# A change to a kernel

A Trainium2 kernel in raw Bass. Each change is traced through the code before it is run; then its result is given, and at the end why.

## The inputs

From the reference program:

~~~python
D_MODEL = 1024
BATCH = 1
SEQ = 256
DEPTH = 1
D_RNN = D_MODEL
N_RNN_BLOCKS = 8
RNN_BLOCK = D_RNN // N_RNN_BLOCKS
RNN_CONV_W = 4
LRU_C = 8.0
D_CONF = D_MODEL
CONF_CONV_W = 31
N_GROUPS = 4
EXPERTS_PER_GROUP = 8
N_EXPERTS = N_GROUPS * EXPERTS_PER_GROUP
TOP_K_IN_GROUP = 2
D_EXPERT = 256
RMS_EPS = 1e-6
LN_EPS = 1e-5
SPLITS = (D_RNN, 2 * D_RNN, 2 * D_RNN + D_CONF, 2 * D_RNN + 2 * D_CONF,
          2 * D_RNN + 2 * D_CONF + D_MODEL)
D_IN_PROJ = 2 * D_RNN + 2 * D_CONF + 2 * D_MODEL
kernel_name = "hawk_conformer_hmoe_block"
_drawn_inputs = setup_inputs
def setup_inputs(seed: int = 0) -> dict:
    key = jax.random.key(seed)
    ks = jax.random.split(key, 24)
    f32 = jnp.float32
    L = DEPTH
    def nrm(k, shape, scale):
        return jax.random.normal(k, shape, f32) * scale
    a0 = jax.random.uniform(ks[6], (L, D_RNN), f32, 0.9, 0.999)
    return {
        "x": jax.random.normal(ks[0], (BATCH, SEQ, D_MODEL), f32),
        "g_mix": 1.0 + nrm(ks[1], (L, D_MODEL), 0.01),
        "w_in": nrm(ks[2], (L, D_MODEL, D_IN_PROJ), D_MODEL ** -0.5),
        "rnn_conv_w": nrm(ks[3], (L, RNN_CONV_W, D_RNN), RNN_CONV_W ** -0.5),
        "rnn_conv_b": nrm(ks[4], (L, D_RNN), 0.01),
        "lru_w_r": nrm(ks[5], (L, N_RNN_BLOCKS, RNN_BLOCK, RNN_BLOCK), RNN_BLOCK ** -0.5),
        "lru_b_r": nrm(ks[7], (L, N_RNN_BLOCKS, RNN_BLOCK), 0.01),
        "lru_w_i": nrm(ks[8], (L, N_RNN_BLOCKS, RNN_BLOCK, RNN_BLOCK), RNN_BLOCK ** -0.5),
        "lru_b_i": nrm(ks[9], (L, N_RNN_BLOCKS, RNN_BLOCK), 0.01),
        "lru_a_param": jnp.log(a0) - jnp.log1p(-a0),
        "w_rnn_out": nrm(ks[10], (L, D_RNN, D_MODEL), D_RNN ** -0.5),
        "conf_conv_w": nrm(ks[11], (L, CONF_CONV_W, D_CONF), CONF_CONV_W ** -0.5),
        "conf_conv_b": nrm(ks[12], (L, D_CONF), 0.01),
        "conf_ln_g": 1.0 + nrm(ks[13], (L, D_CONF), 0.01),
        "conf_ln_b": nrm(ks[14], (L, D_CONF), 0.01),
        "w_conf_out": nrm(ks[15], (L, D_CONF, D_MODEL), D_CONF ** -0.5),
        "w_out": nrm(ks[16], (L, D_MODEL, D_MODEL), D_MODEL ** -0.5),
        "g_ffn": 1.0 + nrm(ks[17], (L, D_MODEL), 0.01),
        "w_group_router": nrm(ks[18], (L, D_MODEL, N_GROUPS), D_MODEL ** -0.5),
        "b_group_router": nrm(ks[19], (L, N_GROUPS), 0.01),
        "w_expert_router": nrm(ks[20], (L, D_MODEL, N_EXPERTS), D_MODEL ** -0.5),
        "b_expert_router": nrm(ks[21], (L, N_EXPERTS), 0.01),
        "w_gate": nrm(ks[22], (L, N_EXPERTS, D_MODEL, D_EXPERT), D_MODEL ** -0.5),
        "w_up": nrm(ks[23], (L, N_EXPERTS, D_MODEL, D_EXPERT), D_MODEL ** -0.5),
        "w_down": nrm(jax.random.fold_in(key, 99), (L, N_EXPERTS, D_EXPERT, D_MODEL), D_EXPERT ** -0.5),
        "g_final": 1.0 + nrm(jax.random.fold_in(key, 100), (D_MODEL,), 0.01),
    }
def setup_inputs(seed=0):
    import zlib
    import numpy as np
    out = dict(_drawn_inputs(seed))
    spreads = {}
    factors = {'g_mix': 12.03,
     'rnn_conv_b': 8.801,
     'lru_b_r': 36.98,
     'lru_b_i': 29.551,
     'conf_ln_g': 200.0,
     'conf_ln_b': 200.0,
     'b_group_router': 21.568,
     'b_expert_router': 64.0,
     'g_final': 181.31,
     'conf_conv_b': 8.0,
     'g_ffn': 8.0}
    for name, (base, spread) in spreads.items():
        noise = np.random.default_rng([zlib.crc32(name.encode()), seed]).standard_normal(out[name].shape)
        drawn = base * np.exp(spread * noise) if base else spread * noise
        out[name] = __import__('jax').numpy.asarray(drawn.astype(out[name].dtype))
    for name, factor in factors.items():
        out[name] = (out[name] * factor).astype(out[name].dtype)
    return out
~~~

## The kernel

This version passes the check below. Parts that the changes do not touch are left out, as marked.

~~~python
from contextlib import ExitStack
import concourse.bass as bass
from concourse import mybir
F32 = mybir.dt.float32
F32R = mybir.dt.float32r
BF16 = mybir.dt.bfloat16
I32 = mybir.dt.int32
ALU = mybir.AluOpType
ACT = mybir.ActivationFunctionType
ENG = mybir.EngineType
AX = mybir.AxisListType.X
P = 128
T = 256
TC = T // P
D = 1024
KC = D // P
CONVW = 31
RNNW = 4
LRU_C = 8.0
RMS_EPS = 1e-6
LN_EPS = 1e-5
NG = 4
NE = 32
PER_GROUP = NE // NG
FE = 256
FC = FE // P
SLOTS = 64
QUAD = 4
NQ = NE // QUAD
PANEL = 2048
PN = PANEL // KC
SEG = D // PN
NMIX = 9 * SEG
UNITS = 6
RING = 8
SPAN = 4
LOW = 6
K_RNN, K_GELU, K_GA, K_GB, K_YA, K_YB, K_WOUT = (n * SEG for n in range(2, 9))
SPLIT = [1, 2, 3] + list(range(K_GA, NMIX))
HI_SLOT, MIX_SLOT = SEG, 2 * SEG
R_GMIX, R_RCB, R_RCW, R_BR, R_BI, R_A, R_CCB, R_LNG, R_LNB, R_GFFN, R_CCW = 0, 1, 2, 6, 7, 8, 9, 10, 11, 12, 13
NROW = R_CCW + CONVW
def bcast(ap, axis, n):
    shape = list(ap.shape)
    shape[axis] = n
    return ap.broadcast_to(shape)
def build(nc, x, g_mix, w_in, rnn_conv_w, rnn_conv_b, lru_w_r, lru_b_r, lru_w_i, lru_b_i, lru_a_param,
# ... lines 48 to 52 left out
    def sb(name, shape, dt=F32, where=None):
        return (where or stack).enter_context(nc.sbuf_tensor(name, shape, dt))
    def loop(engine, lo, hi):
        return nc.Fori(lo, hi, engines=(engine,), hint_back_edge=True)
    def sem(name):
        return stack.enter_context(nc.semaphore(name))
    with stack:
# ... lines 60 to 64 left out
        par = sb("par", [P, KC, NROW])
# ... lines 66 to 82 left out
        MIXER = [("bufG", 0), ("cpad", CONVW - 1), ("bufC", 0), ("bufA", RNNW - 1), ("gateA", 0),
                 ("bufB", 0), ("bufD", 0), ("gateB", 0)]
        with ExitStack() as alias:
            bufG, cpad, bufC, bufA, gateA, bufB, bufD, gateB = (
                sb(name, [P, KC, T + pad], F32, alias) for name, pad in MIXER)
        bufG_r, cpad_r, bufC_r, bufA_r, gateA_r, _, _, _ = (
            sb(name + "_r", [P, KC, T + pad], F32R, mixer_mem) for name, pad in MIXER)
        vecs = bufB[0:NROW, 0:4, :].rearrange("p a b -> p (a b)")
        rdiag = bufD[:, 0, :].rearrange("p (t a) -> p t a", t=TC)
        lruw = gateB[:, :, :].rearrange("p (w a) (h j) -> p w (a h) j", w=2, h=2)
        lsc = sb("lsc", [P, 8, KC], F32, mixer_mem)
        cacc = sb("cacc", [P, 2, T], F32, mixer_mem)
# ... lines 95 to 97 left out
        ring_high = sb("ring_high", [P, 2 * (RING - LOW), PANEL], F32, moe_mem)
        with ExitStack() as alias:
            hg = sb("hg", [P, TC, D], F32, alias)
        xslot = sb("xslot", [P, KC, QUAD * SLOTS], F32, moe_mem)
# ... lines 102 to 106 left out
        y_hi = sb("y_hi", [P, D], F32R, moe_mem)
        y_lo = sb("y_lo", [P, D], F32R, moe_mem)
        sgate = sb("sgate", [P, FE], F32, moe_mem)
        hid = sb("hid", [P, FE], F32, moe_mem)
        hidT = sb("hidT", [P, FC, P], F32, moe_mem)
        logit = sb("logit", [P, TC, NG + NE], F32, moe_mem)
        rt = sb("rt", [P, 12, TC, NE], F32, moe_mem)
        mask = sb("mask", [P, TC, NE], BF16, moe_mem)
        comb_hl = sb("comb_hl", [P, TC, NE, 2], F32R, moe_mem)
        rank = sb("rank", [P, TC, NE + QUAD], F32, moe_mem)
        rank_q = sb("rank_q", [QUAD, NQ, T], BF16, moe_mem)
        rankT = sb("rankT", [NE, T], BF16, moe_mem)
        ps = stack.enter_context(nc.psum_tensor("ps", [P, 8, 512], F32))
        x_in = [sem(f"x_in{tc}") for tc in range(TC)]
        vec_in = sem("vec_in")
        lruw_in = sem("lruw_in")
        router_in = sem("router_in")
        gains_in = sem("gains_in")
        mixw_full = [sem(f"mixw_full{i}") for i in range(SEG)]
        ex_full = [sem(f"ex_full{i}") for i in range(RING)]
        out_done = sem("out_done")
        gp_step = sem("gp_step")
        dve_step = sem("dve_step")
        act_step = sem("act_step")
        dve_rdiag = sem("dve_rdiag")
        pe_rstd = sem("pe_rstd")
        dve_rstd = sem("dve_rstd")
        dve_u = sem("dve_u")
        pe_par = sem("pe_par")
        par_ready = sem("par_ready")
        act_ssq = sem("act_ssq")
        dve_var = sem("dve_var")
        act_std = sem("act_std")
        act_whi = sem("act_whi")
        dve_wlo = sem("dve_wlo")
        act_split = sem("act_split")
        dve_split = sem("dve_split")
        act_lexp = sem("act_lexp")
        act_tap = sem("act_tap")
        dve_labs = sem("dve_labs")
        dve_lsc = sem("dve_lsc")
        pe_chunk = sem("pe_chunk")
        act_evac = sem("act_evac")
        dve_conv4 = sem("dve_conv4")
        pe_lru = sem("pe_lru")
        act_lru = sem("act_lru")
        dve_lru = sem("dve_lru")
        dve_cmul = sem("dve_cmul")
        dve_conv = sem("dve_conv")
        pe_sum = sem("pe_sum")
        dve_cent = sem("dve_cent")
        act_sq = sem("act_sq")
        dve_norm = sem("dve_norm")
        act_silu = sem("act_silu")
        dve_yb = sem("dve_yb")
        pe_wout = sem("pe_wout")
        dve_h = sem("dve_h")
        pe_hT = sem("pe_hT")
        act_hT = sem("act_hT")
        dve_gw = sem("dve_gw")
        pe_logit = sem("pe_logit")
        dve_rstd2 = sem("dve_rstd2")
        dve_hg = sem("dve_hg")
        act_hn = sem("act_hn")
        dve_hn = sem("dve_hn")
        dve_route = sem("dve_route")
        act_rexp = sem("act_rexp")
        pe_rank = sem("pe_rank")
        dve_mask = sem("dve_mask")
        dve_rank = sem("dve_rank")
        pe_rankT = sem("pe_rankT")
        dve_comb = sem("dve_comb")
        dve_rankT = sem("dve_rankT")
        rounds_ready = sem("rounds_ready")
        rankq_in = sem("rankq_in")
        pe_scat = sem("pe_scat")
        dve_sel = sem("dve_sel")
        pe_gather = sem("pe_gather")
        act_xslot = sem("act_xslot")
# ... lines 186 to 204 left out
        def rows_by_chunk(w):
            return w.rearrange("(k p) n -> p k n", p=P)
        win_v = rows_by_chunk(w_in[0])
        tail_v = [rows_by_chunk(w[0]) for w in (w_rnn_out, w_conf_out, w_out)]
        SEG_RNN, SEG_GELU, SEG_CVAL, SEG_CGATE, SEG_GA, SEG_GB = range(6)
        C_HALVES = (slice(0, KC // 2), slice(KC // 2, KC))
        def unit(u):
            return ring[:, 2 * u:2 * u + 2, :] if u < LOW else ring_high[:, 2 * (u - LOW):2 * (u - LOW) + 2, :]
        def slot_kn(t, s):
            return t[:, s, :].rearrange("p (k n) -> p k n", k=KC)
# ... lines 215 to 221 left out
        def _(sp):
# ... lines 223 to 226 left out
            def load_unit(g, n):
                pair, part = n % UNITS // 3, n % 3
                dst = unit(n % RING)
                for j in range(2):
# ... lines 231 to 234 left out
                    else:
                        e = g % NQ * QUAD + (2 * pair + j)
                        src = w_down[0, bass.ds(e, 1), :, :].rearrange("a (f p) n -> p (a f) n", p=P)
                        d = dst[:, j, :].rearrange("p (f n) -> p f n", f=FC)
                    sp.dma_start(d, src).then_inc(ex_full[n % RING], 16)
            def place_free(g, n):
                pair, part = (n - RING) % UNITS // 3, (n - RING) % 3
                if part < 2:
                    sp.wait_ge(pe_gu, g * 2 + (pair + 1))
                else:
                    sp.wait_ge(pe_down, g * 2 + (pair + 2))
            order = [(seg, p) for p in range(SEG) for seg in (SEG_CVAL, SEG_CGATE)]
            order += [(seg, p) for seg in (SEG_RNN, SEG_GELU, SEG_GA, SEG_GB, 6, 7, 8) for p in range(SEG)]
            for k in range(NMIX):
                if k >= SEG:
                    sp.wait_ge(pe_chunk, KC + 2 * (k - SEG + 1))
                seg, p = order[k]
                if seg < 6:
                    src = win_v[:, :, seg * D + p * PN: seg * D + (p + 1) * PN]
                else:
                    src = tail_v[seg - 6][:, :, p * PN:(p + 1) * PN]
                sp.dma_start(slot_kn(ring, MIX_SLOT + k % SEG), src).then_inc(mixw_full[k % SEG], 16)
                if k in (K_RNN, K_RNN + SEG // 2):
                    load_unit(0, (k - K_RNN) // 2)
            sp.wait_ge(pe_chunk, KC + 8 * KC)
            sp.wait_ge(dve_yb, 1)
            sp.dma_start(gffn[:, :], bcast(g_ffn, 0, P)).then_inc(gains_in, 16)
# ... lines 262 to 286 left out
        def _(gp):
            n = [0]
            def link(ins):
                n[0] += 1
                ins.then_inc(gp_step, 1)
                gp.wait_ge(gp_step, n[0])
            link(gp.memset(ident[:, :], 0.0))
            link(gp.memset(ones[:, :], 1.0))
# ... lines 295 to 308 left out
            link(gp.tensor_scalar(selT[:, :, :].rearrange("p a (b t) -> p (a b) t", b=TC),
                                  bcast(ones[:, :].rearrange("p (a t) -> p a t", a=1), 1, 2 * TC),
                                  0.0, None, ALU.mult))
            gp.memset(wslot[:, :], 0.0).then_inc(dve_ws, 1)
            gp.wait_ge(dve_ws, 1)
# ... lines 314 to 326 left out
        def _(act):
            for r, v in param_rows[5:]:
                act.dma_start(vecs[r:r + v.shape[0], :], v).then_inc(vec_in, 16)
            def ready(func, n):
                act.activation(stat[:, 16 + n:17 + n], ones[:, 0:1], func)
            act.wait_ge(gp_step, 2)
            ready(ACT.Sqrt, 0)
            for tc in range(TC):
                act.wait_ge(x_in[tc], 16)
                act.activation(gateA[:, 4 * tc:4 * tc + 4, :].rearrange("p a b -> p (a b)"), hres[:, tc, :], ACT.Square,
                               accum_out=stat[:, tc:tc + 1]).then_inc(act_ssq, 1)
            act.wait_ge(dve_var, 1)
            act.activation(stat[:, 4:6], stat[:, 2:4], ACT.Sqrt).then_inc(act_std, 1)
            act.wait_ge(pe_chunk, KC)
            act.wait_ge(par_ready, 1)
            for c in range(KC):
                act.activation(actT[:, c, :], ps[:, c % 4, c // 4 * T:(c // 4 + 1) * T], ACT.Copy,
                               scale=par[:, c, R_GMIX:R_GMIX + 1]).then_inc(act_evac, 1)
            def take_conformer(i):
                for b in range(4):
                    act.wait_ge(pe_chunk, i * 4 + (KC + b + 1))
                    c = bass.ds(i * 2 + b % 2, 1)
                    d = cpad[:, c, CONVW - 1:] if b < 2 else gateA[:, c, :]
                    act.activation(d.rearrange("p a b -> p (a b)"), ps[:, b, 0:T],
                                   ACT.Copy if b < 2 else ACT.Sigmoid).then_inc(act_evac, 1)
            def weight_hi(k):
                act.wait_ge(mixw_full[k % SEG], 16 * (k // SEG + 1))
                act.activation(ring_r[:, HI_SLOT + k % SEG, :], ring[:, MIX_SLOT + k % SEG, :], ACT.Copy
                               ).then_inc(act_whi, 1)
            def take_panel(k, func, dst, before=None):
                for m in (2 * k, 2 * k + 1):
                    c = m % KC
                    act.wait_ge(pe_chunk, KC + m + 1)
                    if before:
                        before(c)
                    act.activation(dst[:, c, 0:T], ps[:, m % 4, 0:T], func).then_inc(act_evac, 1)
            def take_ga(p):
                take_panel(K_GA + p, ACT.Sigmoid, gateA, before=lambda c: act.wait_ge(dve_cmul, c + 1))
            def take_gb(p):
                take_panel(K_GB + p, ACT.Sigmoid, gateB)
            def take_ya(p):
                take_panel(K_YA + p, ACT.Copy, bufD)
            act.wait_ge(dve_u, KC)
            act.activation(u_hi[:, :, :], actT[:, :, :], ACT.Copy).then_inc(act_split, 1)
            for k in SPLIT[:3]:
                weight_hi(k)
            act.wait_ge(dve_labs, 1)
            act.activation(lsc[:, 1, :], lsc[:, 0, :], ACT.Exp, scale=-1.0).then_inc(act_lexp, 1)
            ready(ACT.Sigmoid, 3)
            take_conformer(0)
            with loop(ENG.Activation, 1, SEG) as i:
                take_conformer(i)
            act.wait_ge(gp_step, 6)
            with loop(ENG.Activation, 0, KC // 4) as i:
                for b in range(4):
                    c = bass.ds(i * 4 + b, 1)
                    act.wait_ge(pe_chunk, i * 4 + (3 * KC + b + 1))
                    act.activation(bufA[:, c, RNNW - 1:].rearrange("p a b -> p (a b)"), ps[:, b, 0:T], ACT.Copy
                                   ).then_inc(act_evac, 1)
                    act.wait_ge(act_evac, i * 4 + (3 * KC + b + 1))
                    w, bias = (par[:, c, r:r + 1].rearrange("p a b -> p (a b)") for r in (R_RCW, R_RCB))
                    act.activation(bufB[:, c, :].rearrange("p a b -> p (a b)"),
                                   bufA[:, c, 0:T].rearrange("p a b -> p (a b)"), ACT.Identity,
                                   scale=w, bias=bias).then_inc(act_tap, 1)
            for p in range(SEG):
                if p >= 2:
                    weight_hi(K_GA + p - 2)
                take_panel(K_GELU + p, ACT.Gelu_apprx_tanh, bufG)
            weight_hi(K_GA + 2)
            for m in range(2 * KC):
                c, w = m // 2, m % 2
                act.wait_ge(pe_lru, m + 1)
                row = (R_BR, R_BI)[w]
                act.activation((bufC, bufD)[w][:, c, :], ps[:, 4 + m % 4, 0:T], ACT.Sigmoid,
                               bias=par[:, c, row:row + 1]).then_inc(act_lru, 1)
            weight_hi(K_GA + 3)
            take_ga(0)
            act.wait_ge(dve_lsc, 1)
            act.wait_ge(act_lru, 2 * KC)
            act.wait_ge(dve_conv4, KC)
            for c in range(KC):
                act.activation(bufA[:, c, 0:T], bufC[:, c, :], ACT.Tanh, scale=lsc[:, 7, c:c + 1]
                               ).then_inc(act_lru, 1)
            weight_hi(K_GA + 4)
            for c in range(KC):
                act.wait_ge(act_lru, 2 * KC + c + 1)
                act.activation(bufC[:, c, :], bufC[:, c, :], ACT.Exp, scale=lsc[:, 7, c:c + 1]
                               ).then_inc(act_lru, 1)
            take_ga(1)
            act.wait_ge(dve_lru, 1)
            act.wait_ge(act_lru, 4 * KC)
            act.activation(bufB[:, :, :], bufC[:, :, :], ACT.Square).then_inc(act_lru, 1)
            take_ga(2)
            weight_hi(K_GA + 5)
            act.wait_ge(dve_lru, 2)
            act.activation(bufA[:, :, 0:T], bufB[:, :, :], ACT.Sqrt, scale=-1.0).then_inc(act_lru, 1)
            take_ga(3)
            weight_hi(K_GA + 6)
            take_gb(0)
            act.wait_ge(dve_lru, 4)
            act.activation(bufA_r[:, :, 0:T], bufG[:, :, :], ACT.Copy).then_inc(act_split, 1)
            act.wait_ge(dve_cent, 1)
            act.activation(bufB[:, :, :], cpad[:, :, CONVW - 1:], ACT.Square).then_inc(act_sq, 1)
            weight_hi(K_GA + 7)
            take_gb(1)
# ... lines 432 to 440 left out
            for c in range(KC):
                act.activation(bufC[:, c, :], cpad[:, c, CONVW - 1:], ACT.Silu, scale=par[:, c, R_LNG:R_LNG + 1],
                               bias=par[:, c, R_LNB:R_LNB + 1]).then_inc(act_silu, 1)
            act.wait_ge(act_silu, KC)
            for half in C_HALVES:
                act.activation(cpad_r[:, half, 0:T], bufC[:, half, :], ACT.Copy).then_inc(act_split, 1)
            weight_hi(K_GA + 11)
            take_ya(1)
# ... lines 449 to 452 left out
            for p in range(SEG):
                weight_hi(K_YB + 2 + p)
                for c in (2 * p, 2 * p + 1):
                    act.wait_ge(dve_yb, 2 * c + 2)
                    act.activation(bufA_r[:, c, 0:T], gateA[:, c, :], ACT.Copy).then_inc(act_split, 1)
            weight_hi(K_WOUT + 2)
            weight_hi(K_WOUT + 3)
            def squares(p):
                for tc in range(TC):
                    act.wait_ge(dve_h, 2 * p + tc + 1)
                    act.activation(gateB[:, 2 * p + tc, :], hres[:, tc, p * PN:(p + 1) * PN], ACT.Square,
                                   accum_out=ssp[:, tc, p:p + 1]).then_inc(act_ssq, 1)
            def take_hT(p):
                for c in (2 * p, 2 * p + 1):
                    act.wait_ge(pe_hT, c + 1)
                    act.activation(actT[:, c, :], ps[:, c % 2, 0:T], ACT.Copy).then_inc(act_hT, 1)
            ready(ACT.Sqrt, 1)
            for p in range(SEG):
# ... lines 471 to 488 left out
            def weighted_hi(pair, downs, weights):
                act.wait_ge(pe_down, downs)
                act.wait_ge(dve_ws, weights)
                act.activation(y_hi[:, :], ps[:, 6:8, :].rearrange("p a b -> p (a b)"), ACT.Copy,
                               scale=wslot[:, pair:pair + 1]).then_inc(act_yhi, 1)
            act.wait_ge(dve_rankT, 1)
            with loop(ENG.Activation, 0, n_rounds * NQ) as g:
                for c in range(KC // 2):
# ... lines 497 to 499 left out
                    act.activation(xslot[:, 2 * c:2 * c + 2, :].rearrange("p a b -> p (a b)"), ps[:, 4 + c % 2, :],
                                   ACT.Copy).then_inc(act_xslot, 1)
                weighted_hi(1, g * 2 + 1, g * 4 + 1)
                for pair in range(2):
# ... lines 504 to 511 left out
            for half in range(2):
                act.wait_ge((pe_down_half, pe_down)[half], n_rounds * (2 * NQ) + half)
                act.activation(y_hi[:, half * 512:(half + 1) * 512], ps[:, 6 + half, :], ACT.Copy,
                               scale=wslot[:, 1:2]).then_inc(act_yhi, 1)
            ready(ACT.Sqrt, 2)
            act.wait_ge(pe_scat, n_rounds * (4 * NQ) + 4)
# ... lines 518 to 524 left out
        def _(v):
            n = [0]
            def step(ins):
                n[0] += 1
                ins.then_inc(dve_step, 1)
                return n[0]
            def link(ins):
                v.wait_ge(dve_step, step(ins))
            def weight_lo(k):
                v.wait_ge(act_whi, SPLIT.index(k) + 1)
                v.tensor_tensor(ring_r[:, MIX_SLOT + k % SEG, :], ring[:, MIX_SLOT + k % SEG, :],
                                ring_r[:, HI_SLOT + k % SEG, :].bitcast(F32), ALU.subtract).then_inc(dve_wlo, 1)
            def operand_lo(count, lo, full, hi):
                v.wait_ge(act_split, count)
                v.tensor_tensor(lo, full, hi.bitcast(F32), ALU.subtract).then_inc(dve_split, 1)
            v.wait_ge(act_ssq, TC)
            v.tensor_scalar(stat[:, 2:4], stat[:, 0:2], 1.0 / D, RMS_EPS, ALU.mult, ALU.add
                            ).then_inc(dve_var, 1)
            v.wait_ge(pe_par, 1)
            v.tensor_copy(par[:, :, :].rearrange("p k r -> p (k r)"), ps[:, 7, 0:KC * NROW]).then_inc(par_ready, 1)
            v.wait_ge(act_std, 1)
            link(v.reciprocal(stat[:, 6:8], stat[:, 4:6]))
            v.wait_ge(gp_step, 3)
            for tc in range(TC):
                v.tensor_scalar(rdiag[:, tc, :], ident[:, :], stat[:, 6 + tc:7 + tc], None, ALU.mult
                                ).then_inc(dve_rdiag, 1)
            v.wait_ge(pe_rstd, 1)
            v.tensor_copy(lnw[:, 2, :], ps[:, 6, 0:T]).then_inc(dve_rstd, 1)
            v.wait_ge(dve_rstd, 1)
            for c in range(KC):
                v.wait_ge(act_evac, c + 1)
                v.tensor_tensor(actT[:, c, :], actT[:, c, :], lnw[:, 2, :], ALU.mult).then_inc(dve_u, 1)
            v.wait_ge(par_ready, 1)
            a_par = par[:, :, R_A:R_A + 1].rearrange("p k r -> p (k r)")
            link(v.tensor_scalar(lsc[:, 2, :], a_par, -1.0, None, ALU.mult))
            v.tensor_tensor(lsc[:, 0, :], lsc[:, 2, :], a_par, ALU.max).then_inc(dve_labs, 1)
            v.wait_ge(dve_u, KC)
            operand_lo(1, u_lo[:, :, :], actT[:, :, :], u_hi[:, :, :])
            for k in SPLIT[:3]:
                weight_lo(k)
            v.wait_ge(act_lexp, 1)
            link(v.tensor_scalar(lsc[:, 2, :], lsc[:, 1, :], 2.0, None, ALU.add))
            link(v.reciprocal(lsc[:, 3, :], lsc[:, 2, :]))
            link(v.tensor_tensor(lsc[:, 4, :], lsc[:, 1, :], lsc[:, 3, :], ALU.mult))
            link(v.tensor_tensor(lsc[:, 5, :], lsc[:, 4, :], lsc[:, 4, :], ALU.mult))
            link(v.tensor_scalar(lsc[:, 6, :], lsc[:, 5, :], 1.0 / 19, None, ALU.mult))
            for odd in (17, 15, 13, 11, 9, 7, 5, 3):
                link(v.scalar_tensor_tensor(out=lsc[:, 6, :], in0=lsc[:, 6, :], scalar=1.0 / odd,
                                            in1=lsc[:, 5, :], op0=ALU.add, op1=ALU.mult))
            link(v.scalar_tensor_tensor(out=lsc[:, 6, :], in0=lsc[:, 6, :], scalar=1.0,
                                        in1=lsc[:, 4, :], op0=ALU.add, op1=ALU.mult))
            link(v.tensor_scalar(lsc[:, 3, :], a_par, 0.0, LRU_C, ALU.min, ALU.mult))
            v.scalar_tensor_tensor(out=lsc[:, 7, :], in0=lsc[:, 6, :], scalar=-2.0 * LRU_C,
                                   in1=lsc[:, 3, :], op0=ALU.mult, op1=ALU.add).then_inc(dve_lsc, 1)
            def conv(lo, hi, src, acc, dst, taps, w_row, b_row, before, done, between={}, first=0):
                per = 2 * (taps - 1 - first)
                base = n[0] - lo * per
                with loop(ENG.DVE, lo, hi) as i:
                    before(i)
                    for k in range(first, taps):
                        if k in between:
                            between[k]()
                        for j in range(2):
                            c = bass.ds(i * 2 + j, 1)
                            s = src[:, c, k:k + T].rearrange("p a b -> p (a b)")
                            a, d = (x(c, j).rearrange("p a b -> p (a b)") for x in (acc, dst))
                            w = par[:, c, w_row + k:w_row + k + 1].rearrange("p a b -> p (a b)")
                            if k == 0:
                                b = par[:, c, b_row:b_row + 1].rearrange("p a b -> p (a b)")
                                ins = v.tensor_scalar(a, s, w, b, ALU.mult, ALU.add)
                            else:
                                if k > first:
                                    v.wait_ge(dve_step, i * per + (base + 2 * (k - 1 - first) + j + 1))
                                ins = v.scalar_tensor_tensor(out=d if k == taps - 1 else a, in0=s, scalar=w,
                                                             in1=a, op0=ALU.mult, op1=ALU.add)
                            ins.then_inc(done if k == taps - 1 else dve_step, 1)
                n[0] += per * (hi - lo)
            def gated(i):
                v.wait_ge(act_evac, i * 4 + (KC + 4))
                for j in range(2):
                    cc = bass.ds(i * 2 + j, 1)
                    c = cpad[:, cc, CONVW - 1:].rearrange("p a b -> p (a b)")
                    v.tensor_tensor(c, c, gateA[:, cc, :].rearrange("p a b -> p (a b)"), ALU.mult
                                    ).then_inc(dve_cmul, 1)
                v.wait_ge(dve_cmul, i * 2 + 2)
            def conformer_conv(lo, hi, between={}):
                conv(lo, hi, cpad, lambda c, j: cacc[:, j:j + 1, :], lambda c, j: cpad[:, c, CONVW - 1:],
                     CONVW, R_CCW, R_CCB, gated, dve_conv, between)
            v.wait_ge(gp_step, 14)
            conformer_conv(0, 3)
            conv(0, KC // 2, bufA, lambda c, j: bufB[:, c, :], lambda c, j: bufB[:, c, :], RNNW, R_RCW, R_RCB,
                 lambda i: v.wait_ge(act_tap, i * 2 + 2), dve_conv4, first=1)
            weight_lo(K_GA + 0)
            weight_lo(K_GA + 1)
            conformer_conv(3, 4, between={5: lambda: weight_lo(K_GA + 2), 15: lambda: weight_lo(K_GA + 3),
                                          24: lambda: weight_lo(K_GA + 4)})
            v.wait_ge(act_lru, 2 * KC)
            v.wait_ge(dve_conv4, KC)
            v.tensor_tensor(bufD[:, :, :], bufD[:, :, :], bufB[:, :, :], ALU.mult).then_inc(dve_lru, 1)
            v.wait_ge(act_lru, 4 * KC + 1)
            v.scalar_tensor_tensor(out=bufB[:, :, :], in0=bufB[:, :, :], scalar=1.0, in1=bufA[:, :, 0:T],
                                   op0=ALU.add, op1=ALU.mult).then_inc(dve_lru, 1)
            weight_lo(K_GA + 5)
            v.wait_ge(act_lru, 4 * KC + 2)
            v.tensor_tensor(bufD[:, :, :], bufD[:, :, :], bufA[:, :, 0:T], ALU.mult).then_inc(dve_lru, 1)
            v.wait_ge(dve_lru, 3)
            for c in range(KC):
                last = step(v.tensor_tensor_scan(bufB[:, c, :], bufC[:, c, :], bufD[:, c, :], 0.0,
                                                 ALU.mult, ALU.add))
            weight_lo(K_GA + 6)
            v.wait_ge(dve_step, last)
            v.wait_ge(act_evac, 5 * KC)
            v.tensor_tensor(bufG[:, :, :], bufG[:, :, :], bufB[:, :, :], ALU.mult).then_inc(dve_lru, 1)
            centred = cpad[:, :, CONVW - 1:]
            v.wait_ge(pe_sum, 1)
            link(v.tensor_scalar(lnw[:, 0, :], ps[:, 4, 0:T], 1.0 / D, None, ALU.mult))
            v.tensor_tensor(centred, centred, bcast(lnw[:, 0:1, :], 1, KC), ALU.subtract).then_inc(dve_cent, 1)
            operand_lo(2, bufG_r[:, :, :], bufG[:, :, :], bufA_r[:, :, 0:T])
            weight_lo(K_GA + 7)
            weight_lo(K_GA + 8)
            v.wait_ge(pe_sum, 2)
            v.tensor_scalar(lnw[:, 1, :], ps[:, 5, 0:T], 1.0 / D, LN_EPS, ALU.mult, ALU.add).then_inc(dve_cent, 1)
            weight_lo(K_GA + 9)
            v.wait_ge(act_sq, 2)
            link(v.reciprocal(lnw[:, 0, :], lnw[:, 2, :]))
            v.tensor_tensor(centred, centred, bcast(lnw[:, 0:1, :], 1, KC), ALU.mult).then_inc(dve_norm, 1)
            weight_lo(K_GA + 10)
            for h, half in enumerate(C_HALVES):
                operand_lo(3 + h, bufC_r[:, half, :], bufC[:, half, :], cpad_r[:, half, 0:T])
            weight_lo(K_GA + 11)
            weight_lo(K_GA + 12)
            weight_lo(K_GA + 13)
            v.wait_ge(act_evac, 8 * KC)
            link(v.tensor_tensor(gateA[:, :, :], gateA[:, :, :], bufD[:, :, :], ALU.mult))
            for p in range(SEG):
                for c in (2 * p, 2 * p + 1):
                    v.wait_ge(pe_chunk, KC + 7 * KC + c + 1)
                    v.tensor_tensor(gateB[:, c, :], gateB[:, c, :], ps[:, c % 4, 0:T], ALU.mult).then_inc(dve_yb, 1)
                    v.wait_ge(dve_yb, 2 * c + 1)
                    v.tensor_tensor(gateA[:, c, :], gateA[:, c, :], gateB[:, c, :], ALU.add).then_inc(dve_yb, 1)
                for c in (2 * p, 2 * p + 1):
                    operand_lo(5 + c, gateA_r[:, c, :], gateA[:, c, :], bufA_r[:, c, 0:T])
                weight_lo(K_YB + 2 + p)
            weight_lo(K_WOUT + 2)
            for p in range(SEG):
                for tc in range(TC):
                    v.wait_ge(pe_wout, 2 * p + tc + 1)
                    hcol = hres[:, tc, p * PN:(p + 1) * PN]
                    v.tensor_tensor(hcol, hcol, ps[:, 4 + tc, 0:PN], ALU.add).then_inc(dve_h, 1)
                if p == 0:
                    weight_lo(K_WOUT + 3)
                    v.wait_ge(gains_in, 32)
                if p == 1:
                    v.wait_ge(router_in, 64)
                    for c in range(KC):
                        v.tensor_scalar(wrt[:, c, :], wrt[:, c, :], par[:, c, R_GFFN:R_GFFN + 1], None, ALU.mult
                                        ).then_inc(dve_gw, 1)
                for tc in range(TC):
# ... lines 683 to 686 left out
            link(v.tensor_reduce(stat[:, 0:2], ssp[:, :, :], AX, ALU.add))
            v.tensor_scalar(stat[:, 2:4], stat[:, 0:2], 1.0 / D, RMS_EPS, ALU.mult, ALU.add).then_inc(dve_var, 1)
            v.wait_ge(act_std, 2)
            v.reciprocal(stat[:, 6:8], stat[:, 4:6]).then_inc(dve_rstd2, 1)
            v.wait_ge(dve_rstd2, 1)
            def hn_low(tc, half):
                cols = slice(half * D // 2, (half + 1) * D // 2)
                v.wait_ge(act_hn, tc + 1)
                v.scalar_tensor_tensor(out=hn_lo[:, tc, cols], in0=hg[:, tc, cols], scalar=stat[:, 6 + tc:7 + tc],
                                       in1=hn_hi[:, tc, cols].bitcast(F32), op0=ALU.mult, op1=ALU.subtract
                                       ).then_inc(dve_hn, 1)
            def col(k):
                return stat[:, k:k + TC].rearrange("p (t a) -> p t a", a=1)
# ... lines 700 to 706 left out
            el = logit[:, :, NG:NG + NE]
            def first_of(dst, src, top, width, tmp):
                link(v.tensor_tensor(rt[:, tmp, :, 0:width], src, bcast(top, 2, width), ALU.is_equal))
                d = bcast(desc[:, 0:width].rearrange("p (a w) -> p a w", a=1), 1, TC)
                link(v.tensor_tensor(rt[:, tmp, :, 0:width], rt[:, tmp, :, 0:width], d, ALU.mult))
                link(v.tensor_reduce(stat[:, 14:16], rt[:, tmp, :, 0:width], AX, ALU.max))
                link(v.tensor_tensor(dst, rt[:, tmp, :, 0:width], bcast(col(14), 2, width), ALU.is_equal))
# ... lines 714 to 730 left out
            first_of(rt[:, 8, :, :], rt[:, 7, :, :], col(10), NE, 6)
            v.tensor_tensor(mask[:, :, :], rt[:, 5, :, :], rt[:, 8, :, :], ALU.add).then_inc(dve_mask, 1)
            hn_low(0, 0)
            v.wait_ge(pe_rank, 1)
# ... lines 735 to 740 left out
            def fill_sel(q):
                for tc in range(TC):
                    ins = v.tensor_tensor(
                        sel[:, tc, :].rearrange("p (e s) -> p e s", s=SLOTS),
                        bcast(rank[:, tc, q].rearrange("p (e a) -> p e a", a=1), 2, SLOTS),
                        bcast(iota_s[:, :].rearrange("p (a s) -> p a s", a=1), 1, QUAD), ALU.is_equal)
                return ins
# ... lines 748 to 773 left out
            link(v.tensor_copy(hi, rt[:, 10, :, :]))
            v.tensor_tensor(lo, rt[:, 10, :, :], hi.bitcast(F32), ALU.subtract).then_inc(dve_comb, 1)
            v.wait_ge(rounds_ready, 1)
            n_rounds = nc.values_load(rounds[0:1, 0:1], engines=[ENG.DVE], min_val=1, max_val=4)
            own = n[0]
            v.wait_ge(dve_ws, 1)
            def weighted_lo(pair, yhis):
                v.wait_ge(act_yhi, yhis)
                v.scalar_tensor_tensor(out=y_lo[:, :], in0=ps[:, 6:8, :].rearrange("p a b -> p (a b)"),
                                       scalar=wslot[:, pair:pair + 1], in1=y_hi[:, :].bitcast(F32),
                                       op0=ALU.mult, op1=ALU.subtract).then_inc(dve_ylo, 1)
            with loop(ENG.DVE, 0, n_rounds) as r:
                with loop(ENG.DVE, 0, NQ) as q:
                    g = r * NQ + q
                    weighted_lo(1, g * 2 + 1)
                    for pair in range(2):
# ... lines 790 to 796 left out
                        if pair == 0:
                            v.wait_ge(pe_bc, g + 1)
                            v.tensor_scalar(selT[:, :, :].rearrange("p a t -> p (a t)"), ps[:, 5, :],
                                            slot_no[:, 0:1], None, ALU.is_equal).then_inc(dve_selT, 1)
                            v.wait_ge(dve_ws, g * 4 + 3)
                            weighted_lo(0, g * 2 + 2)
                        else:
                            fill_sel(bass.ds((q + 1) * QUAD, QUAD)).then_inc(dve_sel, 1)
                v.wait_ge(dve_sel, (r + 1) * NQ + 1)
                v.tensor_scalar(rank[:, :, :], rank[:, :, :], -float(SLOTS), None, ALU.add).then_inc(dve_step, 1)
                v.wait_ge(dve_selT, (r + 1) * NQ)
                v.tensor_scalar(slot_no[:, :], slot_no[:, :], float(SLOTS), None, ALU.add).then_inc(dve_step, 1)
                v.wait_ge(dve_step, r * 2 + (own + 2))
            v.wait_ge(dve_ws, n_rounds * (4 * NQ) + 1)
# ... lines 811 to 829 left out
        def _(pe):
            def keep_warm(n):
                for _ in range(n):
                    pe.matmul(ps[:, 5, 0:P], ones[:, :], ones[:, :], start=True, stop=True)
            pe.wait_ge(gp_step, 3)
            keep_warm(7)
            for tc in range(TC):
                pe.wait_ge(x_in[tc], 16)
                for c in range(KC):
                    last = pe.transpose(ps[:, c % 4, c // 4 * T + tc * P:c // 4 * T + (tc + 1) * P],
                                        hres[:, tc, c * P:(c + 1) * P], ident[:, :])
            last.then_inc(pe_chunk, KC)
            pe.wait_ge(vec_in, 16 * 11)
            for c in range(KC):
# ... lines 844 to 851 left out
            keep_warm(7)
            def whole_panel(s, p, first=False):
                pe.wait_ge(mixw_full[p], s * 16 + 16)
                w = slot_kn(ring, MIX_SLOT + p)
                for m in (2 * p, 2 * p + 1):
                    pe.wait_ge(act_evac, s * KC + max(KC + m - 3, KC))
                    for k in range(KC):
                        if first:
                            pe.wait_ge(dve_u, k + 1)
                        last = pe.matmul(ps[:, m % 4, 0:T], w[:, k, (m % 2) * P:(m % 2 + 1) * P],
                                         actT[:, k, :], start=(k == 0), stop=(k == KC - 1))
                    last.then_inc(pe_chunk, 1)
            def split_products(dst, w_hi, w_lo, x_hi, x_lo, before=None):
                for k in range(KC):
                    if before:
                        before(k)
                    pe.matmul(dst, w_hi(k), x_hi(k), start=(k == 0), stop=False)
                    pe.matmul(dst, w_hi(k), x_lo(k), start=False, stop=False)
                    last = pe.matmul(dst, w_lo(k), x_hi(k), start=False, stop=(k == KC - 1))
                return last
            def split_panel(k, x_hi, x_lo, before):
                pe.wait_ge(dve_wlo, SPLIT.index(k) + 1)
                w_hi, w_lo = slot_kn(ring_r, HI_SLOT + k % SEG), slot_kn(ring_r, MIX_SLOT + k % SEG)
                for m in (2 * k, 2 * k + 1):
                    before(m)
                    cols = slice((m % 2) * P, (m % 2 + 1) * P)
                    split_products(ps[:, m % 4, 0:T], lambda c: w_hi[:, c, cols], lambda c: w_lo[:, c, cols],
                                   lambda c: x_hi[:, c, 0:T], lambda c: x_lo[:, c, 0:T]).then_inc(pe_chunk, 1)
            def evac_bank(m):
                pe.wait_ge(act_evac, KC + max(m - 3, 0))
            whole_panel(0, 0, first=True)
            pe.wait_ge(dve_split, 1)
# ... lines 884 to 889 left out
            for m in range(2 * KC):
# ... lines 891 to 895 left out
                pe.matmul(ps[:, 4 + m % 4, 0:T], lruw[:, w, c, :], bufB[:, c, :], start=True, stop=True
                          ).then_inc(pe_lru, 1)
            def channel_sums(src, bank):
                for c in range(KC):
                    last = pe.matmul(ps[:, bank, 0:T], ones[:, :], src[:, c, :], start=(c == 0), stop=(c == KC - 1))
                last.then_inc(pe_sum, 1)
            for k in range(K_GA, K_YA):
                split_panel(k, u_hi, u_lo, evac_bank)
                if k == K_GB:
                    pe.wait_ge(dve_conv, KC)
                    channel_sums(cpad[:, :, CONVW - 1:], 4)
                if k == K_YA - 2:
# ... lines 908 to 913 left out
            def yb_bank(m):
                m -= 2 * K_YB
                if m < 4:
                    pe.wait_ge(act_evac, 8 * KC + m - 3)
                else:
                    pe.wait_ge(dve_yb, 2 * (m - 3) - 1)
            for k in range(K_YB, K_WOUT):
                split_panel(k, cpad_r, bufC_r, yb_bank)
            def h_transposes(p):
                for c in (2 * p, 2 * p + 1):
                    if c >= 2:
                        pe.wait_ge(act_hT, c - 1)
                    for tc in range(TC):
                        pe.wait_ge(dve_h, 2 * p + tc + 1)
                        last = pe.transpose(ps[:, c % 2, tc * P:(tc + 1) * P], hres[:, tc, c * P:(c + 1) * P],
                                            ident[:, :])
                    last.then_inc(pe_hT, 1)
            def logits(p):
                for c in (2 * p, 2 * p + 1):
                    pe.wait_ge(act_hT, c + 1)
                    for tc in range(TC):
                        last = pe.matmul(ps[:, 2 + tc, 0:NG + NE], actT[:, c, tc * P:(tc + 1) * P], wrt[:, c, :],
                                         start=(c == 0), stop=(c == KC - 1))
                return last
            for p in range(SEG):
                pe.wait_ge(dve_wlo, SPLIT.index(K_WOUT + p) + 1)
                w_hi, w_lo = slot_kn(ring_r, HI_SLOT + p), slot_kn(ring_r, MIX_SLOT + p)
                for tc in range(TC):
# ... lines 942 to 944 left out
                    split_products(ps[:, 4 + tc, 0:PN], lambda k: bufA_r[:, k, tok], lambda k: gateA_r[:, k, tok],
                                   lambda k: w_hi[:, k, :], lambda k: w_lo[:, k, :],
                                   before=(lambda k: pe.wait_ge(dve_split, 4 + k + 1)) if p == tc == 0 else None
                                   ).then_inc(pe_wout, 1)
                if p >= 1:
# ... lines 950 to 956 left out
            logits(SEG - 1).then_inc(pe_logit, 1)
            pe.wait_ge(gp_step, 14)
            for b in (6, 7):
                last = pe.matmul(ps[:, b, :], selT[:, 0, 0:P], selT[:, :, :].rearrange("p a t -> p (a t)"),
# ... lines 961 to 982 left out
            def scatter(pair, y, halves=(0, 1), stop=False):
                for nn in halves:
                    for tc in range(TC):
                        last = pe.matmul(ps[:, 2 * tc + nn, :], selT[:, pair, tc * P:(tc + 1) * P],
                                         y[:, nn * 512:(nn + 1) * 512], start=False, stop=stop,
                                         skip_group_check=True)
                last.then_inc(pe_scat, 1)
# ... lines 990 to 995 left out
                def wait_unit(n):
                    n += u * UNITS
                    pe.wait_ge(ex_full[n % RING], i * (32 * SPAN * UNITS // RING) + 32 * (n // RING + 1))
                    return unit(n % RING)
# ... lines 1000 to 1068 left out
_INS = ["x", "g_mix", "w_in", "rnn_conv_w", "rnn_conv_b", "lru_w_r", "lru_b_r", "lru_w_i", "lru_b_i",
# ... lines 1070 to 1072 left out
def kernel(**inputs):
# ... lines 1074 to 1078 left out
    for name in _INS:
        a = np.ascontiguousarray(inputs[name])
        arrays[f"in_{name}"] = a
        args.append(nc.dram_tensor(f"in_{name}", a.shape, mybir.dt.from_np(a.dtype), kind="ExternalInput").ap())
    shape = inputs["x"].shape
    out = nc.dram_tensor("out", shape, F32, kind="ExternalOutput").ap()
# ... lines 1085 to 1088 left out
~~~

## The check

Each version is built for the chip and then run in the instruction-level simulator with its race detector on. The run must end, and the outputs must be finite and agree with the reference within bounds. A version can fail by a data race, a semaphore race, a deadlock, NaN or inf, wrong values, a read of memory that it has not written, or a refusal by the build. The simulator fills memory that was never written with NaN and refuses most reads of bytes that still belong to an earlier tile. The race detector takes semaphore waits and drains, with what follows from them, as order. Queue order serves between TensorE's matmuls and transposes, except in the row-tile case below; on another engine it does not order a compute instruction's write after an earlier compute instruction's read, whatever the distance. It also counts as data races, when nothing orders them, two engines on one PSUM bank and 32-partition quadrant, reads included; two matmuls from different row tiles of one tiling mode into one bank and quadrant; and two Pool instructions in which different Q7 cores both read or both write the same 16 partitions, the cores being counted from each operand's start partition. A wait on an engine's compute instruction covers its earlier compute instructions. Most reads of SBUF or PSUM bytes last written under another tensor's name are refused, padding included.

## Change 1, to the kernel above

~~~diff
--- before.py
+++ after.py
@@ -143,6 +143,7 @@
         dve_split = sem("dve_split")
         act_lexp = sem("act_lexp")
         act_tap = sem("act_tap")
+        act_ctap = sem("act_ctap")
         dve_labs = sem("dve_labs")
         dve_lsc = sem("dve_lsc")
         pe_chunk = sem("pe_chunk")
@@ -373,21 +374,29 @@
             act.wait_ge(dve_labs, 1)
             act.activation(lsc[:, 1, :], lsc[:, 0, :], ACT.Exp, scale=-1.0).then_inc(act_lexp, 1)
             ready(ACT.Sigmoid, 3)
+            def first_taps(i):
+                act.wait_ge(dve_cmul, i * 2 + 2)
+                for c in (2 * i, 2 * i + 1):
+                    act.activation(bufC[:, c, :], cpad[:, c, 0:T], ACT.Identity, scale=par[:, c, R_CCW:R_CCW + 1],
+                                   bias=par[:, c, R_CCB:R_CCB + 1]).then_inc(act_ctap, 1)
+            def take_rnn(i):
+                for b in range(4):
+                    c = i * 4 + b
+                    act.wait_ge(pe_chunk, 3 * KC + c + 1)
+                    act.activation(bufA[:, c, RNNW - 1:], ps[:, b, 0:T], ACT.Copy).then_inc(act_evac, 1)
+                    act.wait_ge(act_evac, 3 * KC + c + 1)
+                    act.activation(bufB[:, c, :], bufA[:, c, 0:T], ACT.Identity, scale=par[:, c, R_RCW:R_RCW + 1],
+                                   bias=par[:, c, R_RCB:R_RCB + 1]).then_inc(act_tap, 1)
+            act.wait_ge(gp_step, 7)
             take_conformer(0)
-            with loop(ENG.Activation, 1, SEG) as i:
+            first_taps(0)
+            with loop(ENG.Activation, 1, SEG - 1) as i:
                 take_conformer(i)
-            act.wait_ge(gp_step, 6)
-            with loop(ENG.Activation, 0, KC // 4) as i:
-                for b in range(4):
-                    c = bass.ds(i * 4 + b, 1)
-                    act.wait_ge(pe_chunk, i * 4 + (3 * KC + b + 1))
-                    act.activation(bufA[:, c, RNNW - 1:].rearrange("p a b -> p (a b)"), ps[:, b, 0:T], ACT.Copy
-                                   ).then_inc(act_evac, 1)
-                    act.wait_ge(act_evac, i * 4 + (3 * KC + b + 1))
-                    w, bias = (par[:, c, r:r + 1].rearrange("p a b -> p (a b)") for r in (R_RCW, R_RCB))
-                    act.activation(bufB[:, c, :].rearrange("p a b -> p (a b)"),
-                                   bufA[:, c, 0:T].rearrange("p a b -> p (a b)"), ACT.Identity,
-                                   scale=w, bias=bias).then_inc(act_tap, 1)
+            first_taps(1)
+            take_conformer(SEG - 1)
+            take_rnn(0)
+            first_taps(2)
+            take_rnn(1)
             for p in range(SEG):
                 if p >= 2:
                     weight_hi(K_GA + p - 2)
@@ -576,14 +585,14 @@
             link(v.tensor_scalar(lsc[:, 3, :], a_par, 0.0, LRU_C, ALU.min, ALU.mult))
             v.scalar_tensor_tensor(out=lsc[:, 7, :], in0=lsc[:, 6, :], scalar=-2.0 * LRU_C,
                                    in1=lsc[:, 3, :], op0=ALU.mult, op1=ALU.add).then_inc(dve_lsc, 1)
-            def conv(lo, hi, src, acc, dst, taps, w_row, b_row, before, done, between={}, first=0):
+            def conv(lo, hi, src, acc, dst, taps, w_row, b_row, before, done, between={}, first=0, start=None):
                 per = 2 * (taps - 1 - first)
                 base = n[0] - lo * per
                 with loop(ENG.DVE, lo, hi) as i:
                     before(i)
                     for k in range(first, taps):
                         if k in between:
-                            between[k]()
+                            between[k](i)
                         for j in range(2):
                             c = bass.ds(i * 2 + j, 1)
                             s = src[:, c, k:k + T].rearrange("p a b -> p (a b)")
@@ -596,7 +605,7 @@
                                 if k > first:
                                     v.wait_ge(dve_step, i * per + (base + 2 * (k - 1 - first) + j + 1))
                                 ins = v.scalar_tensor_tensor(out=d if k == taps - 1 else a, in0=s, scalar=w,
-                                                             in1=a, op0=ALU.mult, op1=ALU.add)
+                                                             in1=start(c) if start and k == first else a, op0=ALU.mult, op1=ALU.add)
                             ins.then_inc(done if k == taps - 1 else dve_step, 1)
                 n[0] += per * (hi - lo)
             def gated(i):
@@ -606,18 +615,27 @@
                     c = cpad[:, cc, CONVW - 1:].rearrange("p a b -> p (a b)")
                     v.tensor_tensor(c, c, gateA[:, cc, :].rearrange("p a b -> p (a b)"), ALU.mult
                                     ).then_inc(dve_cmul, 1)
-                v.wait_ge(dve_cmul, i * 2 + 2)
-            def conformer_conv(lo, hi, between={}):
+            def conformer_conv(lo, hi, before, **how):
                 conv(lo, hi, cpad, lambda c, j: cacc[:, j:j + 1, :], lambda c, j: cpad[:, c, CONVW - 1:],
-                     CONVW, R_CCW, R_CCB, gated, dve_conv, between)
+                     CONVW, R_CCW, R_CCB, before, dve_conv, **how)
             v.wait_ge(gp_step, 14)
-            conformer_conv(0, 3)
+            gated(0)
+            how = dict(first=1, start=lambda c: bufC[:, c, :].rearrange("p a b -> p (a b)"),
+                       between={20: lambda i: gated(i + 1)})
+            conformer_conv(0, 1, lambda i: v.wait_ge(act_ctap, 2), **how)
+            def tap_and_sums(i):
+                v.wait_ge(act_ctap, i * 2 + 2)
+                v.wait_ge(dve_conv, i * 2)
+            conformer_conv(1, 3, tap_and_sums, **how)
             conv(0, KC // 2, bufA, lambda c, j: bufB[:, c, :], lambda c, j: bufB[:, c, :], RNNW, R_RCW, R_RCB,
                  lambda i: v.wait_ge(act_tap, i * 2 + 2), dve_conv4, first=1)
             weight_lo(K_GA + 0)
             weight_lo(K_GA + 1)
-            conformer_conv(3, 4, between={5: lambda: weight_lo(K_GA + 2), 15: lambda: weight_lo(K_GA + 3),
-                                          24: lambda: weight_lo(K_GA + 4)})
+            def input_and_sums(i):
+                v.wait_ge(dve_cmul, KC)
+                v.wait_ge(dve_conv, KC - 2)
+            conformer_conv(3, 4, input_and_sums, between={5: lambda i: weight_lo(K_GA + 2), 15: lambda i: weight_lo(K_GA + 3),
+                                          24: lambda i: weight_lo(K_GA + 4)})
             v.wait_ge(act_lru, 2 * KC)
             v.wait_ge(dve_conv4, KC)
             v.tensor_tensor(bufD[:, :, :], bufD[:, :, :], bufB[:, :, :], ALU.mult).then_inc(dve_lru, 1)
~~~

### Trace

1. Hunks in order.
 - A semaphore `act_ctap` is added.
 - On ACT, `first_taps(i)` is new: it reads `cpad[:, c, 0:T]` and `par`, and writes `bufC`. `take_rnn` unrolls the old RNN loop. `act.wait_ge(gp_step, 7)` comes before `take_conformer(0)`, the wait for 6 goes, and the conformer loop covers trips 1 and 2 only.
 - In `conv`, `between` callbacks receive `i`, and a `start` operand replaces `in1` at the first tap.
 - `gated` loses its closing wait on `dve_cmul`.
 - The DVE conformer calls become (0,1), (1,3) and (3,4), with new `before` functions. `gated(i + 1)` is issued at tap 20.

2. Constants. KC = 8, PN = 256, SEG = 4. `act_evac` reaches 8 after the input evacuation, 12, 16, 20 and 24 after conformer trips 0 to 3, and 32 after the RNN channels. `dve_cmul` gains 2 per `gated`, 8 in total.

3. Can ACT and DVE wait on each other?
 - ACT order is take_conformer 0, taps 0, conformer 1 and 2, taps 1, conformer 3, rnn 0, taps 2, rnn 1.
 - DVE `gated(0)` waits for `act_evac` 12, which conformer 0 gives. Taps 0 wait for `dve_cmul` 2, then raise `act_ctap` to 2, and DVE trip 0 starts.
 - At k = 20 `gated(1)` waits for 16, from conformer 1, which needs no DVE tap. Taps 1 need `dve_cmul` 4, given there.
 - DVE trip 1 needs `act_ctap` 4, from taps 1. Its `gated(2)` needs `act_evac` 20, already met before taps 1. Taps 2 need `dve_cmul` 6, from that `gated(2)`.
 - DVE trip 2 needs `act_ctap` 6. Its `gated(3)` needs 24, from conformer 3, which stands before taps 2 on ACT. The chain always goes forward.

4. Does PE or SP close a cycle through `take_rnn(0)`, now ahead of taps 2? It waits for `pe_chunk` 25 to 28. The printed `whole_panel` waits for `mixw_full` and for `act_evac` of chunks three or more back, and SP waits for `pe_chunk`. None of these counts needs a conformer tap. The calls in lines 884 to 889 are left out; the previous RNN loop also preceded the RNN convolution, whose start needs `act_tap`.

5. RNN counts in the unrolled form. For c = 0, `pe_chunk` 25 and own `act_evac` 25. For c = 4 (i = 1, b = 0), 29 and 29. For c = 7, 32 and 32. The old expressions give the same numbers. Bank b equals c % 4. Integer c makes `bufA[:, c, RNNW - 1:]` and `par[:, c, r:r+1]` two-dimensional, so dropping the rearranges is right.

6. What stands in for the removed `v.wait_ge(dve_cmul, i * 2 + 2)`? Products written by `gated` must be complete before the taps read them. In trips 0 to 2 DVE waits for `act_ctap` 2i + 2, raised by ACT instructions behind `act.wait_ge(dve_cmul, i * 2 + 2)`, so completion reaches DVE through ACT. In trip 3 `v.wait_ge(dve_cmul, KC)` asks for 8 directly.

7. The last tap writes `cpad[:, c, 30:286]`, while ACT's tap 0 reads `cpad[:, c, 0:256]`. Could the write overtake the read? Channels 0 and 1 wait for `act_ctap` 2, channels 2 and 3 for 4, channels 4 and 5 for 6; each counts both channels. Channels 6 and 7 have no ACT tap read. DVE's tap 29 read is complete before tap 30 by the `dve_step` wait.

8. `cacc` is reused between trips, and the removed wait had covered that too. Tap 30 of trip 0 reads `cacc[:, j]`, and tap 1 of trip 1 writes it. `tap_and_sums(1)` waits for `dve_conv` 2, trip 2 for 4, and `input_and_sums` for 6. Both j are complete each time. The DVE page's warning that DRAIN does not make a read-after-write safe concerns the taps: each later tap has its own `dve_step` wait.

9. `dve_step` arithmetic with `first=1`: per = 2·29 = 58. Call n0 the count before.
 - Trip 0, k = 2, j = 0 waits for n0 + 1, the k = 1 increment. k = 30, j = 1 waits for n0 + 58, the k = 29 increment.
 - The second call has n = n0 + 58 and lo = 1, so base = n0. Trip 1, k = 2 waits for n0 + 59, and trip 2 for n0 + 117.
 - After it n = n0 + 174. The RNN call uses per 4 and adds 16. Trip 3 has per 60, base = n − 180, and at i = 3 starts at n + 1.
 - `gated` raises only `dve_cmul`, so inserting it at k = 20 shifts nothing.

10. `gated(i + 1)` inside trip i touches channels 2i + 2 and 2i + 3, while the taps there use 2i and 2i + 1. ACT has written those channels by the `act_evac` wait 4(i+1) + 12. Trip 2 handles 6 and 7, so `gated(4)` never occurs. `gateA` is rewritten by `take_ga` only after `dve_cmul` c + 1, a total that still reaches 8.

11. `bufC` gets an earlier life. Its writer is ACT under the name `bufC`, and DVE reads it under that name after `act_ctap`. The printed early views `vecs`, `rdiag` and `lruw` sit in bufB, bufD and gateB, not bufC. Does the later Sigmoid overwrite it too early? It waits for `pe_lru`, and that matmul reads `bufB`. Lines 891 to 895, where its wait should stand, are left out. Given the passing matmul's need of finished `bufB`, any `dve_conv4` wait there covers all conformer trips 0 to 2, earlier on DVE. ACT's own older writes are complete through the same chain.

12. Zero padding. `first_taps` reads columns 0 to 29 of `cpad`. The Pool lines writing them are left out, but the `dve_cmul` wait follows DVE's `v.wait_ge(gp_step, 14)`, which the old tap 0 relied on. For `bufA`, 7 is at least the former 6. Whether Pool's step 7 waits on anything is not printed; its early position makes a dependence on conformer evacuation improbable.

13. Legality and values. `ACT.Identity` with [P,1] fp32 scale and bias has the form of the RNN tap. The ScalarE page gives func(scale·in + bias), so tap 0 equals w0·x + b, and tap 1 adds to it from `bufC`. Channels 6 and 7 keep the DVE tap 0. All SBUF inputs start at partition 0. The keywords `first`, `start` and `between` match `conv`, and all three callbacks take `i`. `par` is ready on ACT by the earlier `par_ready` wait.

14. Weighing. No fault follows from the printed lines. The riskiest new access is DVE's in-place last tap on `cpad` beside ACT's read, closed by `v.wait_ge(act_ctap, i * 2 + 2)`. Next is `bufC` against the later Sigmoid, closed through `act.wait_ge(pe_lru, m + 1)`, with PE's side unseen. The forecast is a pass.

Verdict before the run: it passes the check (chance of passing: 90 in 100).

### Result

The version passed the check.

## Why change 1 passed

A near version failed with a data race:

~~~text
RaceCondition: Single-core race (core 0)
WRITE(cacc) without proper synchronization with prior op READ(cacc) which is DVE instruction #99, but this WRITE is only synchronized with DVE instructions through #98.
[cut]
~~~

From that version to this one:

~~~diff
--- before.py
+++ after.py
@@ -621,12 +621,19 @@
             v.wait_ge(gp_step, 14)
             gated(0)
-            conformer_conv(0, 3, lambda i: v.wait_ge(act_ctap, i * 2 + 2), first=1,
-                           start=lambda c: bufC[:, c, :].rearrange("p a b -> p (a b)"),
-                           between={20: lambda i: gated(i + 1)})
+            how = dict(first=1, start=lambda c: bufC[:, c, :].rearrange("p a b -> p (a b)"),
+                       between={20: lambda i: gated(i + 1)})
+            conformer_conv(0, 1, lambda i: v.wait_ge(act_ctap, 2), **how)
+            def tap_and_sums(i):
+                v.wait_ge(act_ctap, i * 2 + 2)
+                v.wait_ge(dve_conv, i * 2)
+            conformer_conv(1, 3, tap_and_sums, **how)
             conv(0, KC // 2, bufA, lambda c, j: bufB[:, c, :], lambda c, j: bufB[:, c, :], RNNW, R_RCW, R_RCB,
                  lambda i: v.wait_ge(act_tap, i * 2 + 2), dve_conv4, first=1)
             weight_lo(K_GA + 0)
             weight_lo(K_GA + 1)
-            conformer_conv(3, 4, lambda i: v.wait_ge(dve_cmul, KC), between={5: lambda i: weight_lo(K_GA + 2), 15: lambda i: weight_lo(K_GA + 3),
+            def input_and_sums(i):
+                v.wait_ge(dve_cmul, KC)
+                v.wait_ge(dve_conv, KC - 2)
+            conformer_conv(3, 4, input_and_sums, between={5: lambda i: weight_lo(K_GA + 2), 15: lambda i: weight_lo(K_GA + 3),
                                           24: lambda i: weight_lo(K_GA + 4)})
             v.wait_ge(act_lru, 2 * KC)
~~~

The easiest place to break was the reuse of `cacc` between trips. The last tap (k = 30) reads `cacc`, and the next trip's k = 1 tap writes it. The passing kernel issued `gated` at the head of each trip and closed it with `v.wait_ge(dve_cmul, i * 2 + 2)`. Those increments came after the previous trip's last taps, so the wait covered them.

The change drops that wait and issues `gated(i + 1)` at tap 20, ahead of the last taps. ACT's `act_ctap` increments then follow only those earlier products, so they no longer prove the last taps finished. In this version `v.wait_ge(dve_conv, i * 2)` does: 2 for trip 1 and 4 for trip 2.

The near version waited only on `act_ctap` there, and its message reports WRITE(cacc) against READ(cacc) in DVE instruction #99, synchronized only through #98. Likely #98 is the j = 1 tap at k = 29, #99 the j = 0 tap at k = 30, and the write the next trip's first tap. The deciding rule comes from the check's statement: DVE queue order does not order a write after an earlier read. The counts come from the code.

On a chip. No chip run of this version is shown, and a pass in the simulator leaves that open.

The trace in hindsight. The forecast was right. Step 8 decided it: it saw that the removed wait had also protected `cacc` and closed the reuse with `dve_conv` 2, 4 and 6. Step 14 ranked the `cpad` access as riskiest; the near run shows that `cacc` was the open one.

Step 4 is false in "chunks three or more back". In the printed `whole_panel`, with s at least 1, m = 0 waits for the chunk one back and m = 1 for the chunk two back; from m = 4 on the distance is four. Its "None of these counts needs a conformer tap" is false too: `pe_chunk` 25 needs `act_evac` 24, which ACT gives behind `first_taps(1)`, and that waits for `dve_cmul` 4, which DVE gives at tap 20 of trip 0. Those taps need only `act_ctap` 2 and `act_evac` 16, both given earlier, so no cycle closes and its conclusion stands.

Steps 4, 11 and 12 rested partly on left-out lines, and step 12 guessed at Pool's step 7. The pass settles those doubts for the simulator only.

To carry over. When an instruction group moves to an earlier point in a loop, list every hazard its wait had closed, and check that reused accumulators such as `cacc` still have a wait or an explicit drain that covers their last reader before the next trip writes them.
